# A change to a kernel

A Trainium2 kernel in Tile for eight cores. Each change is traced through the code before it is run; then its result is given, and at the end why.

## The inputs

From the reference program:

~~~python
D_MODEL = 1024
BATCH = 1
SEQ = 256
DEPTH = 2
D_MIX = D_MODEL
CONV_DIM = D_MIX // 4
CONV_K = 3
MLA_HEADS = 8
MLA_NOPE = 64
MLA_ROPE = 32
MLA_V = 64
MLA_Q_RANK = 384
MLA_KV_RANK = 256
LRU_DIM = D_MIX // 4
LRU_BLOCKS = 4
LRU_BW = LRU_DIM // LRU_BLOCKS
LRU_CONV_K = 4
LRU_C = 8.0
ROPE_THETA = 10000.0
Q_BLOCK = 128
D_FF = 3584
N_EXPERTS = 8
TOP_K = 2
N_DENSE = (DEPTH + 1) // 2
N_MOE = DEPTH // 2
DN_ALPHA = (2.0 * DEPTH) ** 0.25
DN_BETA = (8.0 * DEPTH) ** -0.25
LN_EPS = 1e-5
RMS_EPS = 1e-6
IN_SPLITS = (CONV_DIM, CONV_DIM, CONV_DIM, MLA_Q_RANK, MLA_KV_RANK, MLA_ROPE, LRU_DIM, LRU_DIM)
D_IN = sum(IN_SPLITS)
MIX_SPLITS = (CONV_DIM, MLA_HEADS * MLA_V, LRU_DIM)
kernel_name = "hymba_style_conv_mla_rglru_moe_encoder"
~~~

The reference program's inputs, by name, type and shape, before any split over the cores:

~~~text
x: bfloat16 [1, 256, 1024]
ln_in_g: bfloat16 [1024]
ln_in_b: bfloat16 [1024]
w_in: bfloat16 [2, 1024, 1952]
conv_w: bfloat16 [2, 3, 256]
q_norm_g: bfloat16 [2, 384]
w_uq: bfloat16 [2, 384, 768]
kv_norm_g: bfloat16 [2, 256]
w_ukv: bfloat16 [2, 256, 1024]
lru_conv_w: bfloat16 [2, 4, 256]
lru_conv_b: bfloat16 [2, 256]
lru_wa: bfloat16 [2, 2, 4, 64, 64]
lru_ba: bfloat16 [2, 2, 256]
lru_wi: bfloat16 [2, 2, 4, 64, 64]
lru_bi: bfloat16 [2, 2, 256]
lru_lam: bfloat16 [2, 2, 256]
mix_norm_g: bfloat16 [2, 1024]
w_out: bfloat16 [2, 1024, 1024]
ln1_g: bfloat16 [2, 1024]
ln1_b: bfloat16 [2, 1024]
dense_w_gate: bfloat16 [1, 1024, 3584]
dense_w_up: bfloat16 [1, 1024, 3584]
dense_w_down: bfloat16 [1, 3584, 1024]
moe_w_router: bfloat16 [1, 1024, 8]
moe_w_gate: bfloat16 [1, 8, 1024, 3584]
moe_w_up: bfloat16 [1, 8, 1024, 3584]
moe_w_down: bfloat16 [1, 8, 3584, 1024]
ln2_g: bfloat16 [2, 1024]
ln2_b: bfloat16 [2, 1024]
~~~

## The kernel

This version passes the check below. Parts that the changes do not touch are left out, as marked.

~~~python
import ml_dtypes
import numpy as np
from concourse import bass, mybir
F32 = mybir.dt.float32
F16 = mybir.dt.float16
BF16 = mybir.dt.bfloat16
I32 = mybir.dt.int32
ALU = mybir.AluOpType
AF = mybir.ActivationFunctionType
AX = mybir.AxisListType
GROUPS = [list(range(8))]
ALL8 = ("core_a", "core_b", "hbm")
ALPHA = float((2.0 * 2) ** 0.25)
SCALE = float(96 ** -0.5)
def input_shard_spec():
    return {
        "x": (None, ALL8, None),
        "conv_w": (None, None, ALL8),
        "w_uq": (None, None, ALL8),
        "w_ukv": (None, None, ALL8),
        "lru_wa": (None, None, ("core_a", "core_b"), None, "hbm"),
        "lru_wi": (None, None, ("core_a", "core_b"), None, "hbm"),
# ... lines 23 to 48 left out
def kernel(tc, ins, outs):
    nc = tc.nc
    V, S, G, T, Q = nc.vector, nc.scalar, nc.gpsimd, nc.tensor, nc.sync
    out = outs[0]
    cnp, hnp, bnp = _consts()
    cdr = nc.inline_tensor(cnp, "k_const_f32")
    hdr = nc.inline_tensor(hnp, "k_const_f16")
    bdr = nc.inline_tensor(bnp, "k_const_bf16")
    pid, gpid = Q.partition_id(), G.partition_id()
    own32 = pid * 32
    oth32 = (pid // 2) * 64 + (32 - (pid % 2) * 32)
    def sync_dep(a, b):
        tc.add_manual_dep(
            a.ins, b.ins.name,
            mybir.DependencyInfo(mybir.DependencyClass.Sync, mybir.DependencyReason.DATA),
            reason="pacing",
        )
    from contextlib import ExitStack
    with ExitStack() as es:
        wp = es.enter_context(tc.sbuf_pool(name="wp", bufs=1))
        cp = es.enter_context(tc.sbuf_pool(name="cp", bufs=1))
        bk = es.enter_context(tc.sbuf_pool(name="bk", bufs=1))
        pp = es.enter_context(tc.psum_pool(name="pp", bufs=7))
        pw = es.enter_context(tc.psum_pool(name="pw", bufs=1))
        def ps(dt=F32, n=512):
            return pp.tile([128, n], dt, name="psb", tag="psb")
        mxs = ExitStack()
        wk = mxs.enter_context(tc.sbuf_pool(name="mx", bufs=1))
        def r128(ap):
            return ap.rearrange("(k c) -> k c", c=128)
        xin = cp.tile([32, 1024], BF16, name="xin")
        Q.dma_start(out=xin[:], in_=ins["x"][0])
        identb = cp.tile([128, 128], BF16, name="identb")
        Q.dma_start(out=identb[:], in_=bdr[:, :])
        cones = cp.tile([128, 128], F32, name="cones")
        V.memset(cones[:], 1.0 / 1024)
        pr0 = cp.tile([16, 128], BF16, name="pr0")
        S.dma_start(out=pr0[0:8, :], in_=r128(ins["ln_in_g"][:]))
        S.dma_start(out=pr0[8:16, :], in_=r128(ins["ln_in_b"][:]))
        identh = cp.tile([128, 128], F16, name="identh")
        ones1 = cp.tile([128, 128], F32, name="ones1")
        it16 = cp.tile([128, 256], F16, name="it16")
        iota, tri16 = it16[:, 0:128], it16[:, 128:256]
        rope = wk.tile([128, 512], F32, name="rope")
        ropeo = wk.tile([64, 32], F32, name="ropeo")
        pr = cp.tile([128, 128], BF16, name="pr", tag="pr")
        pr2 = cp.tile([48, 128], BF16, name="pr2")
        epsb = cp.tile([128, 3], F32, name="epsb")
        for i, v in enumerate((1e-5, 1e-6, 1e-18)):
            V.memset(epsb[:, i:i + 1], v)
        V.memset(rope[0:64, 0:256], SCALE)
        V.memset(pr[:], 0.0)
        V.memset(pr2[:], 0.0)
        state = {"gate": None}
        def gate(*insts):
            state["gate"] = insts
        def ld(out_ap, in_ap, q=None):
            d = (q or Q).dma_start(out=out_ap, in_=in_ap)
            for g_ in state["gate"] or ():
                sync_dep(d, g_)
            return d
        W = [dict() for _ in range(2)]
        def load_lat(l, parts=(0, 1)):
            win = ins["w_in"][l].rearrange("(k p) c -> p k c", p=128)
            W[l].setdefault("lat", [])
            for i in parts:
                t = wp.tile([128, 4, 704], BF16, name="lat%d_%d" % (l, i), tag="D%d" % (3 + i))
                ld(t[:, :, 0:672], win[:, 4 * i:4 * i + 4, 768:1440], Q)
                W[l]["lat"].append(t)
        def swap_rope(l):
            for t in W[l]["lat"]:
                for i in (G.tensor_copy(t[:, :, 672:688], t[:, :, 656:672]), G.tensor_copy(t[:, :, 688:704], t[:, :, 640:656])):
                    if l:
                        sync_dep(i, state["ln"])
        def load_mixer(l, mid=None):
            w = W[l]
            win = ins["w_in"][l].rearrange("(k p) c -> p k c", p=128)
            z = w["z"] = wk.tile([128, 8, 224], BF16, name="z%d" % l)
            uq_ = w["uq"] = wk.tile([128, 3, 128], BF16, name="uq%d" % l)
            w["ukv"] = wk.tile([128, 2, 128], BF16, name="ukv%d" % l)
            hb = ((pid if l else gpid) % 2) * 32
            def small():
                for nm in ("lru_wa", "lru_wi"):
                    t = wk.tile([96, 2, 32], BF16, name=nm + str(l))
                    w[nm] = t
                    G.memset(t[:], 0.0)
                    src = ins[nm][l, :, 0].rearrange("d r c -> r d c")
                    for r, o in ((0, hb), (64, 32 - hb)):
                        d = ld(t[r:r + 32], src[bass.ds(o, 32)], None if l else G)
                        if not l:
                            sync_dep(d, state["ln"])
                        yield
            w["small"] = small()
            for j, o in ((4, own32 + 1696), (6, oth32 + 1696), (0, own32), (1, own32 + 256), (2, own32 + 512), (3, own32 + 1440)):
                if j == 1 and mid:
                    mid()
                ld(z[:, :, 32 * j:32 * j + 32], win[:, :, bass.ds(o, 32)])
                if j == 0 and mid:
                    for _ in w["small"]:
                        pass
            ld(uq_[:, :, 0:96], ins["w_uq"][l].rearrange("(k p) c -> p k c", p=128))
            ld(w["ukv"][:], ins["w_ukv"][l].rearrange("(k p) c -> p k c", p=128))
            G.tensor_copy(z[:, :, 160:192], z[:, :, 128:160])
            G.tensor_copy(uq_[:, :, 96:112], uq_[:, :, 80:96])
            G.tensor_copy(uq_[:, :, 112:128], uq_[:, :, 64:80])
        def load_wout(l, halves=(0, 1), mid=None):
            wo = ins["w_out"][l]
            W[l].setdefault("out", [])
            for i in halves:
                t = wp.tile([128, 4, 1024], BF16, name="wout%d_%d" % (l, i), tag="D%d" % (5 + i))
                W[l]["out"].append(t)
                if i == 0 and mid:
                    mid(t)
                    continue
                sm_ = W[l]["small"]
                ld(t[0:64], wo[256 + 256 * i:512 + 256 * i].rearrange("(r p) d -> p r d", p=64))
                next(sm_, None)
                next(sm_, None)
                ld(t[64:96], wo[128 * i:128 * i + 128].rearrange("(r p) d -> p r d", p=32))
                next(sm_, None)
                ld(t[96:128], wo[768 + 128 * i:896 + 128 * i].rearrange("(r p) d -> p r d", p=32))
                next(sm_, None)
        load_lat(0)
        swap_rope(0)
        Q.dma_start(out=rope[64:96, :], in_=cdr[64:96, 0:512])
        for j, o in ((0, own32), (2, oth32)):
            lcw_ = ins["lru_conv_w"][:, :, :].rearrange("l k c -> (l k) c")
            Q.dma_start(out=pr2[0:8, 32 * j:32 * j + 32], in_=lcw_[:, bass.ds(o, 32)])
            Q.dma_start(out=pr2[8:10, 32 * j:32 * j + 32], in_=ins["lru_conv_b"][:, bass.ds(o, 32)])
        Q.dma_start(out=ropeo[:], in_=cdr[0:64, bass.ds(own32, 32)])
        for j, nm in enumerate(("lru_ba", "lru_bi", "lru_lam")):
            G.dma_start(out=pr2[10 + 2 * j:12 + 2 * j, 0:64], in_=ins[nm][:, :, :].rearrange("l d c -> l (d c)"))
        G.dma_start(out=pr2[16:22, 64:96], in_=ins["conv_w"][:, :, :].rearrange("l k c -> (l k) c"))
        G.dma_start(out=pr2[32:38, :], in_=ins["q_norm_g"][:, :].rearrange("l (k c) -> (l k) c", c=128))
        G.dma_start(out=pr2[38:42, :], in_=ins["kv_norm_g"][:, :].rearrange("l (k c) -> (l k) c", c=128))
        def late_params():
            for i, nm in enumerate(("ln1_g", "ln1_b", "ln2_g", "ln2_b")):
                ld(pr[16 + 16 * i:32 + 16 * i, :], ins[nm][:, :].rearrange("l (k c) -> (l k) c", c=128))
                yield
            for l in range(2):
                mg = ins["mix_norm_g"][l]
                rows = pr[90 + 8 * l:98 + 8 * l, :]
                ld(rows[:, 0:64], mg[256:768].rearrange("(r c) -> r c", c=64))
                yield
                ld(rows[:, 64:96], mg[0:256].rearrange("(r c) -> r c", c=32))
                yield
                ld(rows[:, 96:128], mg[768:1024].rearrange("(r c) -> r c", c=32))
                yield
        def transpose_params(after):
            pt_ps = ps(BF16, 1024)
            t = T.transpose(pt_ps[0:128, 0:128], pr[:], identb[:])
            order(t, after)
            V.tensor_copy(pt[:], pt_ps[:, 0:128])
            return t
        wr = cp.tile([128, 8, 8], BF16, name="wr")
        gmask16 = cp.tile([128, 128], BF16, name="gmask16")
        G.tensor_copy(identh[:], identb[:])
        G.memset(gmask16[:], 0.0)
        for a, b, n in ((0, 64, 512), (64, 96, 256), (96, 128, 256)):
            G.memset(gmask16[a:b, a:b], 1.0 / n)
        qmask = cp.tile([128, 128], F32, name="qmask")
        gb4 = wk.tile([4, 2, 2, 128], BF16, name="gb4")
        sel = wk.tile([4, 32, 4], BF16, name="sel")
        gbq = cp.tile([128, 2, 256], BF16, name="gbq")
        gq, bq = gbq[:, 0], gbq[:, 1]
        gsrc = ins["moe_w_gate"][0, 0].rearrange("(k p) c -> p k c", p=128)
        usrc = ins["moe_w_up"][0, 0].rearrange("(k p) c -> p k c", p=128)
        dsrc = ins["moe_w_down"][0, 0].rearrange("(j p) c -> p j c", p=128)
        dgu = wp.tile([128, 8, 896], BF16, name="dgu", tag="D0")
        dd = wp.tile([128, 4, 1024], BF16, name="dd", tag="D2")
        V.memset(dd[64:128, 3], 0.0)
        mg_t, mu_t = {}, {}
        def load_ff(which, j, pool=None):
            ts, src, nm = ((mg_t, gsrc, "mg"), (mu_t, usrc, "mu"))[which]
            t = (pool or wp).tile([128, 8, 512], BF16, name="%s%d" % (nm, j))
            ts[j] = t
            for hf in range(2):
                ld(t[:, 4 * hf:4 * hf + 4, :], src[:, 4 * hf:4 * hf + 4, 512 * j:512 * j + 512])
        pt = cp.tile([128, 128], F32, name="pt")
        pt2 = cp.tile([128, 48], F32, name="pt2")
        pin = cp.tile([128, 16], F32, name="pin")
        x0 = wk.tile([128, 8, 32], F32, name="x0", tag="uu")
        dgc = wk.tile([96, 4, 96], F16, name="dgc")
        dgs = wk.tile([96, 3, 32], F16, name="dgs")
        def load_x0():
            xp_ = ps(BF16, 1024)
            for k in range(8):
                xi = T.transpose(xp_[:, 32 * k:32 * k + 32], xin[:, 128 * k:128 * k + 128], identb[0:32, 0:32])
            warm(3, xi)
            V.tensor_copy(x0[:].rearrange("p k t -> p (k t)"), xp_[:, 0:256])
        def load_pin(after, mm):
            pp_ = ps(BF16, 1024)
            t = T.transpose(pp_[:, 0:16], pr0[:], identb[0:16, 0:16])
            order(t, mm)
            order(S.copy(pin[:], pp_[:, 0:16]), after)
            return t
        def params(mm, dve):
            order(V.tensor_copy(pr2[0:10, 32:64], pr2[0:10, 0:32]), dve)
            pt_ps = ps(BF16, 1024)
            order(T.transpose(pt_ps[0:128, 0:48], pr2[:], identb[0:48, 0:48]), mm)
            V.tensor_copy(pt2[:], pt_ps[:, 0:48])
            build_taps(0, V)
        def build_taps(l, eng):
            for e, t, r, n, o, m in ((G, dgc, slice(0, 96), 4, 4 * l, 96), (eng, dgs, slice(64, 96), 3, 16 + 3 * l, 32)):
                e.tensor_tensor(t[r], identb[r, r].unsqueeze(1).to_broadcast([m, n, m]), pt2[r, o:o + n].unsqueeze(2).to_broadcast([m, n, m]), ALU.mult)
        LN_EPS, RMS_EPS, TINY = (epsb[:, i:i + 1] for i in range(3))
        table = {"ins": None}
        wps = pw.tile([128, 512], F32, name="wps")
        def warm(n, after=None):
            for _ in range(n):
                m = T.matmul(wps[:], identb[:], identb[:].unsqueeze(1).to_broadcast([128, 4, 128]), start=True, stop=True)
                if after is not None:
                    order(m, after)
                after = m
            return after
        def order(a, b):
            tc.add_manual_dep(
                a.ins, b.ins.name,
                mybir.DependencyInfo(mybir.DependencyClass.NoSync, mybir.DependencyReason.DATA),
                reason="activation table order",
            )
        def use_table(name, after=()):
            p = S.preload_act_table_set(name)
            for a in after:
                order(p, a)
            if table["ins"] is not None:
                order(p, table["ins"])
            table["ins"] = p
        def act(*a, **k):
            i = S.activation(*a, **k)
            if table["ins"] is not None:
                order(i, table["ins"])
            return i
        def power(dst, src, eps, p, scale=1.0):
            act(dst, src, AF.Ln, bias=eps, scale=scale)
            return act(dst, dst, AF.Exp, scale=p)
        LNT, TANHT = "natural_log_exp_and_others", "exp_and_others"
        use_table(LNT)
        ones_d = cones[:]
        V.memset(ones1[:], 1.0)
        cosT, sinT = rope[0:96, 0:256], rope[64:96, 256:512]
        coso, sino = ropeo[0:32, :], ropeo[32:64, :]
        sp = cp.tile([64, 8], F32, name="sp")
        def decay_rates():
            lam = pt2[0:64, 14:16]
            nl, e, w1, d1, ln, mk = (cp.tile([64, 2], F32, name="sp%d" % i) for i in range(6))
            S.activation(nl[:], lam, AF.Abs)
            act(e[:], nl[:], AF.Exp, scale=-1.0)
            V.tensor_scalar(out=w1[:], in0=e[:], scalar1=1.0, scalar2=None, op0=ALU.add)
            last = act(ln[:], w1[:], AF.Ln)
            def rest(after):
                order(V.tensor_scalar(out=d1[:], in0=w1[:], scalar1=1.0, scalar2=None, op0=ALU.subtract), after)
                V.tensor_scalar(out=mk[:], in0=d1[:], scalar1=0.0, scalar2=None, op0=ALU.is_equal)
                order(V.tensor_add(ln[:], ln[:], mk[:]), after)
                V.tensor_add(d1[:], d1[:], mk[:])
                V.reciprocal(d1[:], d1[:])
                V.tensor_mul(ln[:], ln[:], d1[:])
                V.tensor_mul(ln[:], ln[:], e[:])
                order(V.tensor_scalar(out=nl[:], in0=lam, scalar1=-1.0, scalar2=0.0, op0=ALU.mult, op1=ALU.max), after)
                V.tensor_add(ln[:], ln[:], nl[:])
                V.tensor_scalar(out=sp[:, 0:2], in0=ln[:], scalar1=2.0, scalar2=None, op0=ALU.mult)
                V.tensor_scalar(out=sp[:, 6:8], in0=ln[:], scalar1=-4.0, scalar2=None, op0=ALU.mult)
                order(V.tensor_scalar(out=sp[:, 2:6], in0=pt2[0:64, 10:14], scalar1=0.5, scalar2=None, op0=ALU.mult), after)
            state["rest"] = rest
            return last
        xall = cp.tile([128, 2, 8, 128], F16, name="xall", tag="ex0")
        def xk(k):
            return xall[:, k // 4, :, 32 * (k % 4):32 * (k % 4) + 32]
        yall = wk.tile([128, 8, 32], F16, name="yall")
        def xchg(dst, src, stream, **kw):
            with tc.collective(replica_groups=GROUPS, shared_outs=[dst[:]], sems=1, stream=stream) as cc:
                inc = cc.remote_dma_broadcast_einops(dst[:], src[:], remote_sem=cc.sems[0], **kw)
                cc.wait_inc(cc.sems[0], inc, acquire=[dst[:]])
        def xchg_list(items, stream):
            with tc.collective(replica_groups=GROUPS, shared_outs=[d[:] for d, _, _ in items], sems=len(items), stream=stream) as cc:
                incs = [cc.remote_dma_broadcast_einops(d, s_, remote_sem=sem, **kw) for (d, s_, kw), sem in zip(items, cc.sems)]
                for (d, _, _), inc, sem in zip(items, incs, cc.sems):
                    cc.wait_inc(sem, inc, acquire=[d[:]])
        def xchg2(dsts, srcs, stream, **kw):
            xchg_list([(d, s_, kw) for d, s_ in zip(dsts, srcs)], stream)
        def bc(ap, shape, axis):
            return ap.unsqueeze(axis).to_broadcast(shape)
        HALVES = (slice(0, 4), slice(4, 8))
        def layer_norm(r, g, b, nm, make=None, then=None, planes=None, mid=None, hot=0, router=False, split=False):
            st = bk.tile([128, 2, 2, 33], F32, name="ln_st")
            if router:
                V.memset(st[:, :, :, 32:33], 0.0)
            sq = bk.tile([128, 8, 32], F32, name="ln_sq")
            p_ = ps()
            n = 33 if router else 32
            if router:
                state["rp"] = rp = ps()
            parts = HALVES if make else (slice(0, 8),)
            for h, ks in enumerate(parts):
                if make:
                    make(h)
                sqi = S.activation(sq[:, ks], r[:, ks], AF.Square)
                V.tensor_reduce(out=st[:, h, 0, 0:32], in_=r[:, ks].rearrange("p k t -> p t k"), axis=AX.X, op=ALU.add)
                V.tensor_reduce(out=st[:, h, 1, 0:32], in_=sq[:, ks].rearrange("p k t -> p t k"), axis=AX.X, op=ALU.add)
            for h in range(len(parts)):
                if router:
                    for k in range(4 * h, 4 * h + 4):
                        T.matmul(rp[0:32, 0:8], r[:, k, :], wgc[:, k, :], start=(k == 0), stop=(k == 7))
                    if h:
                        for i in range(4):
                            T.matmul(p_[0:32, 33 * (i % 2) + 32:33 * (i % 2) + 33], st[:, i // 2, i % 2, 0:32], cones[:, 0:1], start=False, stop=False)
                si = T.matmul(p_[:, 0:2 * n], ones_d, st[:, h, :, 0:n], start=(h == 0), stop=(h == len(parts) - 1))
            if mid:
                si = mid(sqi, si)
            warm(hot, si)
            m2 = bk.tile([128, 2, 33], F32, name="ln_m2")
            S.activation(m2[:, 0, 0:n], p_[:, 0:n], AF.Square)
            V.tensor_tensor(m2[:, 1, 0:n], p_[:, n:2 * n], m2[:, 0, 0:n], ALU.subtract)
            rs = bk.tile([128, 33], F32, name="ln_rs")
            state["rs"] = rs
            last = power(rs[:, 0:n], m2[:, 1, 0:n], LN_EPS, -0.5)
            if then:
                use_table(then, [last])
            c = bk.tile([128, 8, 32], F32, name="ln_c")
            sh, shh = [128, 8, 32], [128, 4, 32]
            V.tensor_tensor(c[:], r[:], bc(p_[:, 0:32], sh, 1), ALU.subtract)
            V.tensor_tensor(c[:], c[:], bc(g, sh, 2), ALU.mult)
            xh = bk.tile([128, 8, 32], F16, name="xh", bufs=2)
            for ks in HALVES:
                V.tensor_tensor(c[:, ks], c[:, ks], bc(rs[:, 0:32], shh, 1), ALU.mult)
            for h, ks in enumerate(HALVES):
                state["ln"] = V.tensor_tensor(xh[:, ks], c[:, ks], bc(b[:, ks], shh, 2), ALU.add)
            if router:
                return None, xh
            if split:
                xchg2([xall[:, h] for h in range(2)], [xh[:, ks].rearrange("p k t -> p (k t)") for ks in HALVES], "x", repeat="R p f -> S p R f")
            else:
                xchg2([xall[:]], [xh[:].rearrange("p k t -> p (k t)")], "x", repeat="R p (h f) -> S p h R f", sizes=dict(h=2))
            xo = bk.tile([128, 8, 32], F32, name="x_" + nm, tag="xres", bufs=2)
            state["ln"] = V.tensor_tensor(xo[:], c[:], bc(b, sh, 2), ALU.add)
            return xo, xh
        def mixer(l, x, xh, after_x, after_l, after_y, pre=None):
            w = W[l]
            gate(state["ln"])
            after_x()
            planes = (xh,)
            if l == 0:
                xl = wk.tile([128, 8, 32], F16, name="xl")
# ... lines 392 to 405 left out
            st = wk.tile([128, 2, 32], F32, name="lat_st")
            sq = wk.tile([128, 5, 32], F32, name="lat_sq", tag="uu")
# ... lines 408 to 416 left out
            rs = wk.tile([128, 2, 32], F32, name="lat_rs")
            last = [power(rs[:].rearrange("p a t -> p (a t)"), p_[:, 0:64], RMS_EPS, -0.5)]
            if pre:
                last.append(pre())
            use_table(TANHT, last)
            ln_ = wk.tile([128, 168], F32, name="lat_n", tag="rt")
            lw = wk.tile([128, 168], F16, name="lw%d" % l, tag="lw")
# ... lines 424 to 429 left out
            kr = wk.tile([32, 2, 32], F32, name="kr")
# ... lines 431 to 436 left out
            lall = [wk.tile([128, 8, 168], F16, name="lh%d" % l, tag="lh")]
            srcs = [lw]
            if l == 0:
                V.tensor_copy(lw[:], ln_[:])
                lo = wk.tile([128, 168], F16, name="lo")
                lwi = V.tensor_sub(lo[:], ln_[:], lw[:])
                lall.append(wk.tile([128, 8, 168], F16, name="ll"))
                srcs.append(lo)
                state["rest"](lwi)
            xchg2([t[:] for t in lall], [t[:] for t in srcs], "l", repeat="R p f -> S p R f")
            gate(lwi)
            after_l()
            lv = [t[:, :, 0:160].rearrange("p r (b t) -> p r b t", b=5) for t in lall]
# ... lines 450 to 454 left out
            Y = wk.tile([128, 256], F16, name="Y")
            t1, t2, t3, t5, t6 = (wk.tile([128, 256], F32, name="mt%d" % i) for i in range(5))
            A = wk.tile([96, 260], F16, name="A")
            xp = wk.tile([96, 260], F16, name="xp")
# ... lines 459 to 467 left out
            xc16 = wk.tile([96, 256], F16, name="xc16")
# ... lines 469 to 481 left out
            uu = wk.tile([64, 256], F32, name="uu", tag="uu")
# ... lines 483 to 506 left out
                    T.matmul(kq[:, q], identh[:, rows], lall[pl][:, :, 160:168], start=(q == 0 and pl == 0), stop=(q == 3 and pl == npl - 1))
            for dst, rows, c0, c1 in ((qps, slice(0, 96), 0, 96), (sws, slice(64, 96), 96, 128)):
                n = 0
                for v in lv:
                    for k in range(3):
                        T.matmul(dst[rows, 0:256], w["uq"][:, k, c0:c1], v[:, :, k, :], start=(n == 0), stop=(n == 3 * npl - 1))
                        n += 1
            kvc = wk.tile([128, 2, 8, 32], F16, name="kvc")
            for k in range(2):
                G.tensor_copy(kvc[:, k], lv[0][:, :, 3 + k, :])
            for tb in range(2):
                for k in range(2):
                    vi = T.matmul(vps[:, 64 * tb:64 * tb + 64], kvc[:, k, 4 * tb:4 * tb + 4, :].rearrange("p r t -> p (r t)"), w["ukv"][:, k, 64:128], start=(k == 0), stop=(k == 1))
            Kt = wk.tile([96, 256], F32, name="Kt", tag="Kt")
            Qt = wk.tile([96, 256], F32, name="Qt")
            rt = wk.tile([96, 256], F32, name="rt", tag="rt")
            V.tensor_copy(Kt[:], kps[0:96, 0:256])
            use_table(LNT, th)
            power(sq2, sv, TINY[0:64], 0.5, scale=1.0 / 16)
            qti = V.tensor_tensor(Qt[:], qps[0:96, 0:256], cosT, ALU.mult)
            rti = V.tensor_tensor(rt[64:96], sws[64:96, 0:256], sinT, ALU.mult)
            qadd = V.tensor_add(Qt[64:96], Qt[64:96], rt[64:96])
            if l:
                order(late[0], qadd)
            else:
                order(late[0], qti)
                order(rti, late[0])
            vs = wk.tile([128, 2, 64], F16, name="vs")
            S.copy(vs[:].rearrange("p a d -> p (a d)"), vps[:, 0:128])
            order(V.tensor_mul(uu[:], uu[:], sq2), qadd)
            h0, h1 = t5[96:128, 0:256], t6[96:128, 0:256]
            order(gli, late[0])
            scan = V.tensor_tensor_scan(h0, aa[0:32, :], uu[0:32, :], 0.0, ALU.mult, ALU.add)
            mx = wk.tile([128, 2], F32, name="mx")
            sm = wk.tile([128, 2], F32, name="sm")
            dgm = wk.tile([128, 2, 128], F16, name="dgm")
            P = [wk.tile([128, 256], F16, name="P%d" % b) for b in range(2)]
            warm(2, vi)
            scs = [ps() for _ in range(2)]
            for b in range(2):
                si = T.matmul(scs[b][:, 0:256], Qt[:, 128 * b:128 * b + 128], Kt[:], start=True, stop=True)
                mxi = V.tensor_reduce(out=mx[:, b:b + 1], in_=scs[b][:, 0:256], axis=AX.X, op=ALU.max, negate=True)
                if l:
                    order(scan, mxi)
                else:
                    order(mxi, scan)
                act(P[b][:], scs[b][:, 0:256], AF.Exp, bias=mx[:, b:b + 1], accum_out=sm[:, b:b + 1])
            warm(6, si)
            scan2 = V.tensor_tensor_scan(h1[:, ::-1], aa[32:64, ::-1], uu[32:64, ::-1], 0.0, ALU.mult, ALU.add)
            order(scan2, mxi)
            for b in range(2):
                ri = V.reciprocal(sm[:, b:b + 1], sm[:, b:b + 1])
                order(ri, scan if l else scan2)
                dgi = V.tensor_scalar(out=dgm[:, b], in0=identh[:], scalar1=sm[:, b:b + 1], scalar2=None, op0=ALU.mult)
            if l:
                order(scan2, dgi)
            else:
                order(gli, dgi)
            E = V if l else G
            E.tensor_tensor(h0, h0, h1, ALU.add)
            yl = E.tensor_tensor(Y[96:128, :], h0, gl[96:128, :], ALU.mult)
            PT = [wk.tile([128, 256], F16, name="PT%d" % b) for b in range(2)]
            yp = ps()
            for kb in range(2):
                ptp = ps()
                for b in range(2):
                    T.matmul(ptp[:, 128 * b:128 * b + 128], P[b][:, 128 * kb:128 * kb + 128], dgm[:, b], start=True, stop=True)
                if kb or l:
                    S.copy(PT[kb][:], ptp[:, 0:256])
                else:
                    V.tensor_copy(PT[kb][:], ptp[:, 0:256])
            for kb in range(2):
                ypj = ypi = T.matmul(yp[0:64, 0:256], vs[:, kb], PT[kb][:], start=(kb == 0), stop=(kb == 1))
            yi = V.tensor_copy(Y[0:64, :], yp[0:64, 0:256])
            if l == 0:
                ypi = transpose_params(ypi)
            warm(8 if l else 6, ypi)
            xchg(yall, Y, "y", rearrange="R p (S t) -> S p R t")
            ysq = wk.tile([128, 8, 32], BF16, name="ysq", tag="rt")
            yg = wk.tile([128, 8, 32], F32, name="yg", tag="Kt")
            S.activation(ysq[:], yall[:], AF.Square)
            gate(ypj)
            after_y()
            G.tensor_tensor(yg[:], yall[:], bc(pt[:, 90 + 8 * l:98 + 8 * l], [128, 8, 32], 2), ALU.mult)
            p_ = ps()
            for r in range(8):
                yqi = T.matmul(p_[:, 0:32], gmask16[:], ysq[:, r], start=(r == 0), stop=(r == 7))
            warm(5, yqi)
            yv = wk.tile([128, 32], F32, name="yv")
            power(yv[:], p_[:, 0:32], RMS_EPS, -0.5)
            yn = wk.tile([128, 8, 32], F16, name="yn")
            V.tensor_tensor(yn[:], yg[:], bc(yv[:], [128, 8, 32], 1), ALU.mult)
            op = [ps() for _ in range(2)]
            for b in range(8):
                for r in range(8):
                    oi = T.matmul(op[b // 4][:, 32 * (b % 4):32 * (b % 4) + 32], w["out"][r // 4][:, r % 4, 128 * b:128 * b + 128], yn[:, r, :], start=(r == 0), stop=(r == 7))
            warm(2, oi)
            res = bk.tile([128, 8, 32], F32, name="res")
            def make(h):
                V.scalar_tensor_tensor(out=res[:, HALVES[h]].rearrange("p k t -> p (k t)"), in0=x[:, HALVES[h]].rearrange("p k t -> p (k t)"), scalar=ALPHA, in1=op[h][:, 0:128], op0=ALU.mult, op1=ALU.add)
            return layer_norm(res, pt[:, 16 + 8 * l:24 + 8 * l], pt[:, 32 + 8 * l:40 + 8 * l], "a%d" % l, make, then=TANHT, hot=6 if l else 12, router=bool(l), split=True)
        fall = [cp.tile([128, 8, 128], F16, name="fall%d" % i, tag="ex1%d" % i) for i in range(2)]
        def scatter(pt16):
            xchg2([f[:].rearrange("p r (b t) -> p r b t", b=4) for f in fall], [pt16[:, ks] for ks in HALVES], "f", rearrange="R p b (S t) -> S p R b t")
        def silu_mul(dst, g, u, tmp):
            i = act(tmp, g, AF.Tanh, scale=0.5)
            V.scalar_tensor_tensor(out=tmp, in0=tmp, scalar=1.0, in1=g, op0=ALU.add, op1=ALU.mult)
            V.scalar_tensor_tensor(out=dst, in0=tmp, scalar=0.5, in1=u, op0=ALU.mult, op1=ALU.mult)
            return i
        md = {}
        def load_down(i, a=0, b=4):
            if i == 0 and i not in md:
                t = wp.tile([128, 2, 4, 1024], BF16, name="md01", tag="D0")
                md[0], md[1] = t[:, 0], t[:, 1]
            if i not in md:
                md[i] = wp.tile([128, 4, 1024], BF16, name="md%d" % i, tag="D%d" % i)
            for h in range(a, b, 2):
                e = min(h + 2, b)
                ld(md[i][:, h:e], dsrc[:, 4 * i + h:4 * i + e, :])
        load_x0()
        x, xh = layer_norm(x0, pin[:, 0:8], pin[:, 8:16], "in", planes=1, mid=load_pin, hot=6)
        half = []
        wo0 = ins["w_out"][0]
        def after_gate():
            gate(state["ln"])
            load_wout(0, (0,), half.append)
            ld(half[0][64:96], wo0[0:128].rearrange("(r p) d -> p r d", p=32))
        load_mixer(0, after_gate)
        units = [(ts, src, nm, j, k) for j in range(5) for ts, src, nm in ((mg_t, gsrc, "mg"), (mu_t, usrc, "mu")) for k in range(8)]
        def load_next(n):
            n = int(2 * n)
            while n and units:
                ts, src, nm, j, k = units[0]
                if k == 0:
                    ts[j] = wp.tile([128, 8, 512], BF16, name="%s%d" % (nm, j))
                m = min(2, n, 8 - k)
                ld(ts[j][:, k:k + m, :], src[:, k:k + m, 512 * j:512 * j + 512])
                del units[:m]
                n -= m
        def seg0x():
            load_next(1.5)
        def seg0l():
            small = late_params()
            def some(n):
                for _ in range(n):
                    next(small, None)
            ld(half[0][96:128], wo0[768:896].rearrange("(r p) d -> p r d", p=32))
            ld(dgu[:, :, 0:448], ins["dense_w_gate"][0].rearrange("(k p) c -> p k c", p=128))
            some(4)
            ld(half[0][0:64], wo0[256:512].rearrange("(r p) d -> p r d", p=64))
            some(2)
            t = wp.tile([128, 4, 1024], BF16, name="wout0_1", tag="D6")
            W[0]["out"].append(t)
            ld(t[0:64], wo0[512:768].rearrange("(r p) d -> p r d", p=64))
            some(2)
            some(1)
            ld(t[64:96], wo0[128:256].rearrange("(r p) d -> p r d", p=32))
            some(1)
            ld(t[96:128], wo0[896:1024].rearrange("(r p) d -> p r d", p=32))
            some(1)
            load_next(1.5)
        def seg0y():
            ld(dgu[:, :, 448:896], ins["dense_w_up"][0].rearrange("(k p) c -> p k c", p=128))
            ld(dd[:, 0:3], ins["dense_w_down"][0][0:384].rearrange("(k p) c -> p k c", p=128))
            ld(dd[0:64, 3], ins["dense_w_down"][0][384:448])
            load_lat(1, (0,))
            load_next(0.5)
        def segE():
            ld(wr[:], ins["moe_w_router"][0].rearrange("(k p) e -> p k e", p=128))
            load_lat(1, (1,))
            swap_rope(1)
            load_mixer(1)
            load_wout(1, (0,))
            load_next(3)
            for i, nm in enumerate(("ln2_g", "ln2_b")):
                ld(gb4[:, i], ins[nm][1].rearrange("(f q c) -> q f c", f=2, q=4))
        def segF():
            load_wout(1, (1,))
            load_next(3)
            ld(it16[:], hdr[:, :])
            ld(qmask[:], cdr[:, 512:640])
        def seg1x():
            load_next(3)
        def seg1l():
            load_next(13)
        wrf, wgc = (bk.tile([128, 8, 8], F32, name=n) for n in ("wrf", "wgc"))
        s2, rsum = (bk.tile([128, 16], F32, name=n) for n in ("s2", "rsum"))
        sh88 = [128, 8, 8]
        def router_weights():
            rw = ps()
            T.matmul(rw[:, 0:16], ones1[:], rsum[:], start=True, stop=True)
            S.copy(s2[:], rw[:, 0:16])
            G.tensor_tensor(wgc[:], wgc[:], bc(s2[:, 0:8], sh88, 1), ALU.subtract)
        def seg1y():
            load_next(13)
        x, xh = mixer(0, x, xh, seg0x, seg0l, seg0y, decay_rates)
        gate(state["ln"])
        segE()
        build_taps(1, G)
        G.tensor_tensor(wgc[:], wr[:], bc(pt[:, 24:32], sh88, 2), ALU.mult)
        G.tensor_tensor(wrf[:], wr[:], bc(pt[:, 40:48], sh88, 2), ALU.mult)
        V.tensor_reduce(out=rsum[:, 0:8], in_=wgc[:].rearrange("p k e -> p e k"), axis=AX.X, op=ALU.add)
        V.tensor_scalar(out=rsum[:, 0:8], in0=rsum[:, 0:8], scalar1=1.0 / 1024, scalar2=None, op0=ALU.mult)
        V.tensor_reduce(out=rsum[:, 8:16], in_=wrf[:].rearrange("p k e -> p e k"), axis=AX.X, op=ALU.add)
        hT = bk.tile([128, 4, 256], F16, name="hT", tag="xt")
        G.memset(hT[64:128, 3], 0.0)
        gub = [ps() for _ in range(4)]
        blk = {}
        tmps = [wk.tile([128, 256], F32, name="ft%d" % c, tag=t) for c, t in enumerate(("Kt", "rt", "Qt", "Y"))]
        def ff_up(b, *js):
            for i, j in enumerate(js):
                blk[j] = gub[b][:, 256 * i:256 * i + 256]
            for ks in (range(4), range(4, 8)):
                for i, j in enumerate(js):
                    for k in ks:
                        T.matmul(blk[j], dgu[:, k, 128 * j:128 * j + 128], xk(k), start=(k == 0 and i == 0), stop=(k == 7 and i == len(js) - 1))
        def ff_silu(c):
            m = 128 if c < 3 else 64
            i = act(tmps[c][0:m], blk[c][0:m], AF.Tanh, scale=0.5)
            V.scalar_tensor_tensor(out=tmps[c][0:m], in0=tmps[c][0:m], scalar=1.0, in1=blk[c][0:m], op0=ALU.add, op1=ALU.mult)
            return i
        def ff_mul(q):
            r = slice(64 * (q % 2), 64 * (q % 2) + 64)
            ur = slice(64 - 64 * (q % 2), 128 - 64 * (q % 2))
            V.scalar_tensor_tensor(out=hT[r, q // 2], in0=tmps[q // 2][r], scalar=0.5, in1=blk[(q + 7) // 2][ur], op0=ALU.mult, op1=ALU.mult)
        ff_up(0, 0, 3)
        last = ff_silu(0)
        ff_mul(0)
        last = ff_silu(3)
        for c in (1, 2):
            ff_up(c, c, 3 + c)
            last = ff_silu(c)
            ff_mul(2 * c - 1)
            ff_mul(2 * c)
        ff_up(3, 6)
        ff_mul(5)
        ff_mul(6)
        use_table(LNT, [last])
        router_weights()
        part = bk.tile([128, 8, 256], F16, name="part")
        dps = [ps() for _ in range(4)]
        fi = []
        def ff_down(b, c):
            o = 256 * (b % 2)
            return T.matmul(dps[b // 2][:, o:o + 256], dd[:, c, 128 * b:128 * b + 128], hT[:, c], start=(c == 0 and b % 2 == 0), stop=(c == 3 and b % 2 == 1))
        for c in range(2):
            for b in range(8):
                ff_down(b, c)
        for b2 in range(4):
            for i in range(2):
                ff_down(2 * b2 + i, 2)
                di = ff_down(2 * b2 + i, 3)
            for i in range(2):
                fi_ = (V.tensor_copy if i else S.copy)(part[:, 2 * b2 + i], dps[b2][:, 256 * i:256 * i + 256])
                fi.append(fi_)
        scatter(part)
        warm(6, di)
        gate(*fi)
        segF()
        fsum = [ps() for _ in range(2)]
        res = bk.tile([128, 8, 32], F32, name="res")
        for h in range(2):
            for r in range(8):
                if h and not r:
                    warm(2, fs)
                fs = T.matmul(fsum[h][:, 0:128], identh[:], fall[h][:, r, :], start=(r == 0), stop=(r == 7))
        V.tensor_copy(sel[:], identb[0:4, 0:4].unsqueeze(1).to_broadcast([4, 32, 4]))
        gbp = ps()
        gbi = T.matmul(gbp[:], sel[:].rearrange("p t q -> p (t q)"), gb4[:].rearrange("p i f c -> p (i f c)"), start=True, stop=True)
        order(gbi, fs)
        S.copy(gbq[:].rearrange("p i c -> p (i c)"), gbp[:])
        warm(2, gbi)
        def make(h):
            V.scalar_tensor_tensor(out=res[:, HALVES[h]].rearrange("p k t -> p (k t)"), in0=x[:, HALVES[h]].rearrange("p k t -> p (k t)"), scalar=ALPHA, in1=fsum[h][:, 0:128], op0=ALU.mult, op1=ALU.add)
        x, xh = layer_norm(res, pt[:, 48:56], pt[:, 64:72], "b0", make, hot=6)
        x, xh = mixer(1, x, xh, seg1x, seg1l, seg1y)
        mxs.close()
        wk = lk = es.enter_context(tc.sbuf_pool(name="lk", bufs=1, reuse_waits="tile"))
        lg = wk.tile([32, 8], F32, name="lg")
        V.scalar_tensor_tensor(out=lg[:], in0=state["rp"][0:32, 0:8], scalar=state["rs"][0:32, 32:33], in1=s2[0:32, 8:16], op0=ALU.mult, op1=ALU.add)
        tp = [ps(F16, 1024) for _ in range(2)]
        for k in range(8):
            ti_ = T.transpose(tp[k // 4][0:32, 128 * (k % 4):128 * (k % 4) + 128], xh[:, k, :], identh[:])
        warm(7, ti_)
        xt = bk.tile([32, 1024], F16, name="xt", tag="xt")
        x1i = S.copy(xt[:, 0:512], tp[0][0:32, 0:512])
        m8 = wk.tile([32, 8], F32, name="m8")
        V.max(m8[:], lg[:])
        nm1 = wk.tile([32, 2], F32, name="nm1")
        nmi = V.tensor_scalar(out=nm1[:, 0:1], in0=m8[:, 0:1], scalar1=-1.0, scalar2=None, op0=ALU.mult)
        ee = wk.tile([32, 16], F32, name="ee")
        x2i = V.tensor_copy(xt[:, 512:1024], tp[1][0:32, 0:512])
        order(x2i, nmi)
        order(x1i, act(ee[:, 0:8], lg[:], AF.Exp, bias=nm1[:, 0:1]))
        gates = wk.tile([32, 8], F32, name="gates")
        eei = V.scalar_tensor_tensor(out=ee[:, 8:16], in0=lg[:], scalar=m8[:, 1:2], in1=ee[:, 0:8], op0=ALU.is_ge, op1=ALU.mult, accum_out=nm1[:, 1:2])
        order(eei, x2i)
        V.reciprocal(nm1[:, 1:2], nm1[:, 1:2])
        gi = V.tensor_scalar(out=gates[:], in0=ee[:, 8:16], scalar1=nm1[:, 1:2], scalar2=None, op0=ALU.mult)
        C = cp.tile([128, 2], F32, name="C")
        ones16 = cp.tile([128, 128], F16, name="ones16", tag="pr")
        V.memset(ones16[:], 1.0)
        xg = cp.tile([128, 2, 2, 512], F16, name="xg", tag="ex0")
        xchg_list([(C[:], gates[:], dict(rearrange="R (a h) S -> S (R a) h", sizes=dict(h=2)))] + [
            (xg[:, i], xt[:, 512 * i:512 * i + 512], dict(repeat="R (a h) c -> S (R a) h c", sizes=dict(h=2))) for i in range(2)], "l")
        gate(gi, x1i)
        xq = cp.tile([128, 256], F16, name="xq")
        load_next(40)
        for j in (5, 6):
            load_ff(0, j, lk)
# ... lines 817 to 824 left out
        M = wk.tile([128, 2], F32, name="M")
        M16 = wk.tile([128, 2], F16, name="M16")
# ... lines 827 to 831 left out
        slot = wk.tile([128, 8], F32, name="slot")
        V.tensor_copy(slot[:, 4:8], sp_[:, 0:4])
        cnt = wk.tile([128, 1], I32, name="cnt")
# ... lines 835 to 840 left out
        pout = bk.tile([128, 2, 2, 512], F16, name="pout", tag="part")
        s01 = wk.tile([128, 2, 128], F16, name="s01")
        sg = wk.tile([128, 2, 128], F16, name="sg")
        xe = wk.tile([128, 8, 128], F16, name="xe")
        GT = wk.tile([128, 2, 128], F16, name="GT")
# ... lines 846 to 862 left out
        fe = bk.tile([128, 1024], F16, name="fe", tag="xt")
        def add_rows(o, d):
            S.copy(fe[:, o:o + 512], d[:])
            for h in range(2):
                dp = ps()
                T.matmul(dp[:], GT[:, h], fe[:, o:o + 512], start=True, stop=True)
                dst = pout[:, o // 512, h, :]
                V.tensor_add(dst, dst, dp[:])
        hts = [cp.tile([128, 8, 128], F16, name="hta%d" % i, tag="ex1%d" % i) for i in range(2)]
        hts += [wk.tile([128, 8, 128], F16, name="htb"), wk.tile([128, 4, 128], F16, name="htc")]
        def experts(n):
            for j2 in range(14):
# ... lines 875 to 880 left out
                tmp = bk.tile([128, 256], F32, name="ftmp", tag="ftmp", bufs=2)
# ... lines 882 to 885 left out
            dt_ = [bk.tile([128, 4, 128], F16, name="dt%d" % i, tag=t) for i, t in enumerate(("ln_sq", "ln_c"))]
            def down(i, b, js=range(4)):
                for j in (4 * i + a for a in js):
                    T.matmul(acc[b // 2][:, 128 * (b % 2):128 * (b % 2) + n], md[i][:, j % 4, 128 * b:128 * b + 128], hts[j // 8][:, j % 8, 0:n], start=(j == 0 and b % 2 == 0), stop=(j == 27 and b % 2 == 1))
            def to_rows(g):
                tps = ps(F16, 1024)
                for b in (2 * g, 2 * g + 1):
                    T.transpose(tps[0:n, 128 * (b % 2):128 * (b % 2) + 128], dt_[g // 2][:, b % 4, 0:n], identh[:])
                (V.tensor_copy if g % 2 else S.copy)(fe[0:n, 256 * g:256 * g + 256], tps[0:n, 0:256])
            def to_tokens(g):
                for h in range(2):
                    dp = ps()
                    T.matmul(dp[:, 0:256], GT[0:n, h], fe[0:n, 256 * g:256 * g + 256], start=True, stop=True)
                    (V.tensor_copy if h else S.copy)(pout[:, g // 2, h, 256 * (g % 2):256 * (g % 2) + 256], dp[:, 0:256])
# ... lines 900 to 913 left out
        def overflow():
            route(2)
            d0, d1 = ps(), ps()
            hs = bk.tile([128, 512], F16, name="hs", tag="ln_sq")
            hT2 = bk.tile([128, 4, 128], F16, name="hT2", tag="ln_c")
            for j in range(7):
# ... lines 920 to 923 left out
                for hf in range(2):
                    tmp = bk.tile([128, 256], F32, name="ftmp", tag="ftmp", bufs=2)
# ... lines 926 to 949 left out
        fall = [cp.tile([128, 8, 128], F16, name="fin%d" % i, tag="ex1%d" % i) for i in range(2)]
        xchg2([t[:] for t in fall], [pout[:, f] for f in range(2)], "f", rearrange="R (S a) h (q c) -> S (a h q) R c", sizes=dict(q=4))
        st2 = wk.tile([128, 10], F32, name="st2")
        use_table(LNT, [S.copy(st2[:, 8:9], pout[:, 0, 0, 0:1])])
        rq = bk.tile([128, 256], F32, name="res")
        sqq = bk.tile([128, 256], F32, name="ln_sq")
        mp = ps()
        cols = [slice(128 * f, 128 * f + 128) for f in range(2)]
        tot = bk.tile([128, 256], F32, name="tot", tag="ln_c")
        for f in range(2):
            u = bk.tile([128, 4, 32], F32, name="tot_u%d" % f)
# ... lines 961 to 974 left out
        yq = bk.tile([128, 256], F32, name="ln_c")
        order(V.scalar_tensor_tensor(out=yq[:], in0=rq[:], scalar=mean, in1=gq, op0=ALU.subtract, op1=ALU.mult), vi)
        power(rstd, nvar, LN_EPS, -0.5, scale=-1.0)
        ob = bk.tile([128, 256], BF16, name="ob", tag="xt")
        of = cp.tile([128, 2, 2, 512], BF16, name="of", tag="ex0")
# ... lines 980 to 985 left out
~~~

## The check

Each version is built for the chip and then run in the instruction-level simulator with its race detector on. The run must end, and the outputs must be finite and agree with the reference within bounds. A version can fail by a data race, a semaphore race, a deadlock, NaN or inf, wrong values, a read of memory that it has not written, or a refusal by the build. The simulator fills memory that was never written with NaN and refuses most reads of bytes that still belong to an earlier tile. Tile gives a tile its slot at its first write; tiles of one tag take their slots in the order in which the code first writes them, while other ready work may be reordered; a deadlock over slots is found when the kernel is built.

## Change 1, to the kernel above

~~~diff
--- before.py
+++ after.py
@@ -171,6 +171,10 @@
         load_lat(0)
         swap_rope(0)
         Q.dma_start(out=rope[64:96, :], in_=cdr[64:96, 0:512])
+        half = []
+        wo0 = ins["w_out"][0]
+        load_wout(0, (0,), half.append)
+        ld(half[0][64:96], wo0[0:128].rearrange("(r p) d -> p r d", p=32))
         for j, o in ((0, own32), (2, oth32)):
             lcw_ = ins["lru_conv_w"][:, :, :].rearrange("l k c -> (l k) c")
             Q.dma_start(out=pr2[0:8, 32 * j:32 * j + 32], in_=lcw_[:, bass.ds(o, 32)])
@@ -625,13 +629,7 @@
                 ld(md[i][:, h:e], dsrc[:, 4 * i + h:4 * i + e, :])
         load_x0()
         x, xh = layer_norm(x0, pin[:, 0:8], pin[:, 8:16], "in", planes=1, mid=load_pin, hot=6)
-        half = []
-        wo0 = ins["w_out"][0]
-        def after_gate():
-            gate(state["ln"])
-            load_wout(0, (0,), half.append)
-            ld(half[0][64:96], wo0[0:128].rearrange("(r p) d -> p r d", p=32))
-        load_mixer(0, after_gate)
+        load_mixer(0, lambda: gate(state["ln"]))
         units = [(ts, src, nm, j, k) for j in range(5) for ts, src, nm in ((mg_t, gsrc, "mg"), (mu_t, usrc, "mu")) for k in range(8)]
         def load_next(n):
             n = int(2 * n)
@@ -651,19 +649,17 @@
                 for _ in range(n):
                     next(small, None)
             ld(half[0][96:128], wo0[768:896].rearrange("(r p) d -> p r d", p=32))
+            ld(half[0][0:64], wo0[256:512].rearrange("(r p) d -> p r d", p=64))
             ld(dgu[:, :, 0:448], ins["dense_w_gate"][0].rearrange("(k p) c -> p k c", p=128))
-            some(4)
-            ld(half[0][0:64], wo0[256:512].rearrange("(r p) d -> p r d", p=64))
             some(2)
             t = wp.tile([128, 4, 1024], BF16, name="wout0_1", tag="D6")
             W[0]["out"].append(t)
             ld(t[0:64], wo0[512:768].rearrange("(r p) d -> p r d", p=64))
+            some(3)
+            ld(t[64:96], wo0[128:256].rearrange("(r p) d -> p r d", p=32))
+            some(3)
+            ld(t[96:128], wo0[896:1024].rearrange("(r p) d -> p r d", p=32))
             some(2)
-            some(1)
-            ld(t[64:96], wo0[128:256].rearrange("(r p) d -> p r d", p=32))
-            some(1)
-            ld(t[96:128], wo0[896:1024].rearrange("(r p) d -> p r d", p=32))
-            some(1)
             load_next(1.5)
         def seg0y():
             ld(dgu[:, :, 448:896], ins["dense_w_up"][0].rearrange("(k p) c -> p k c", p=128))
@@ -682,7 +678,7 @@
                 ld(gb4[:, i], ins[nm][1].rearrange("(f q c) -> q f c", f=2, q=4))
         def segF():
             load_wout(1, (1,))
-            load_next(3)
+            load_next(2)
             ld(it16[:], hdr[:, :])
             ld(qmask[:], cdr[:, 512:640])
         def seg1x():
~~~

### Trace

1. The diff, hunk by hunk.
 - Hunk 1: `half`, `wo0`, `load_wout(0, (0,), half.append)` and the `[64:96]` load of that tile move up, between the `rope[64:96]` load and the `pr2` loads on Q (tile `wout0_0`, pool `wp`, tag `D5`).
 - Hunk 2: `after_gate` disappears; `load_mixer(0, ...)` now gets a lambda that only sets the gate.
 - Hunk 3: in `seg0l` the `half[0][0:64]` load goes ahead of the `dgu` load, and the `late_params` steps are spread 2, 3, 3, 2 between the `wout0_1` loads (tag `D6`).
 - Hunk 4: `segF` asks for `load_next(2)` instead of `load_next(3)`.
 No PSUM bank, semaphore argument or tile shape changes.

2. Hunk 1, names. `load_wout`, `ld`, `W` and `wp` are all defined before `load_lat(0)`. In `load_wout` with l = 0 and halves = (0,): `W[0].setdefault("out", [])`, then tile `wout0_0`, then the append, then `if i == 0 and mid:` with the bound method `half.append`, which is truthy, so `mid(t)` runs and `continue` skips the rest. Question: is `W[0]["small"]`, which `load_mixer` creates only later, read too early? The line `sm_ = W[l]["small"]` stands after the `continue`, so it is not reached on this call.

3. Hunk 1, the gate. `ld` loops over `state["gate"] or ()`; `state` is `{"gate": None}` here, so no dependency is added. The early load therefore has no pacing. Does it need one? Its source is an input, which no instruction writes. Its destination is the first tile of tag `D5`; the later ones are `wout1_0` in `segE` and, by `tag="D%d" % i`, `md5`. The first write of `wout0_0` remains first in code order, so there is no earlier holder to wait for, and `wp` was opened at the start with nothing beneath it being recycled. Shapes: `wo0[0:128]` with p = 32 gives [32, 4, 1024], as `half[0][64:96]` does. The old sync edge to `state["ln"]` is labelled "pacing", and no data flows along it to this load.

4. Does the load on Q delay something into a cycle? Q then carries the `pr2` and `ropeo` loads. The new DMA waits for nothing, so those behind it are only later. The consumers of `pr2` wait for their own tile accesses, which Tile orders. No cycle arises.

5. Hunk 2. In `load_mixer(0, mid)` the order of j is 4, 6, 0, 1, 2, 3. At j = 4 and 6 nothing special happens. After j = 0, `if j == 0 and mid` drains `w["small"]`; the lambda is truthy, so this still happens. Each of those four loads is made on G with `sync_dep(d, state["ln"])`, unchanged. At j = 1 the lambda runs `gate(state["ln"])` before the load, as the old function did first. `state["ln"]` was set by `layer_norm` of "in" and is evaluated at the call, to the same instruction. `gate` takes `*insts`, so the value stored is a one-element tuple, iterable in `ld`. What left the block was only the tile creation and one load, both placed in hunk 1.

6. Hunk 3, completeness of `wout0_0`. Its rows: 64:96 early, 96:128 and 0:64 in `seg0l`. `seg0l` is passed as `after_l` and runs inside mixer 0 before the `w["out"][r // 4]` matmuls are traced, so all 128 partitions are written before the read, and Tile orders the two. `W[0]["out"]` holds `wout0_0` first, then `t`, so `w["out"][0]` and `[1]` keep their meaning. `half` and `wo0` are kernel locals bound before `seg0l` runs.

7. Hunk 3, `wout0_1`. Rows 0:64, 64:96 and 96:128 all still have a load: `wo0[512:768]` with p = 64 gives r = 4, and the two p = 32 slices give r = 4. The tile's allocation point relative to `dgu` moves no tag order: `dgu` is alone in `D0` so far, `wout0_1` is first in `D6`.

8. Hunk 3, number of parameter steps. Question: do fewer calls drop a load? `late_params` yields 4 times in the first loop and 3 times for each of two layers: 10. The old calls were 4+2+2+1+1+1 = 11. The new ones are 2+3+3+2 = 10. Each `next` runs up to the next `yield`, and each `ld` precedes its `yield`. Trip 1 loads `ln1_g` into rows 16:32; trip 4 loads `ln2_b` into 64:80; trip 5 starts layer 0 at rows 90:98; trip 10 loads `rows[:, 96:128]` of layer 1 (98:106) and then yields. So the tenth step issues the last load, and the eleventh had only ended the generator. `transpose_params` is called after `after_l()`, so every `pr` load is traced ahead of its read. The remaining rows come from `V.memset(pr[:], 0.0)`.

9. Hunk 4, the count of expert units. There are 5 × 2 × 8 = 80. `n = int(2 * n)`, so the old requests were 3, 3, 1, 6, 6, 6, 26, 26 = 77, and `load_next(40)` took the last 3. Now `segF` takes 4 and the sum is 75.
 - First trip: 0 to 3 in `mg0` as 2 and 1.
 - Middle: `segF` starts at 13 (`mu0`, k = 5): m = 2 to 15, m = min(2, 2, 1) = 1 to 16, then k = 0 creates `mg1` and loads one, to 17. `seg1x` goes 17 to 23, `seg1l` to 49, `seg1y` to 75.
 - Last: `load_next(40)` starts at 75, which is `mu4` (72 to 79), k = 3; its tile was made at 72. It loads 2, 2 and 1, to 80.
 A unit's tile is created exactly when k = 0 is at the front, so no tile is made twice or missed.

10. Do later loads come too late for their readers? `load_next(40)` precedes `experts` and `overflow` in the code; their bodies are partly left out, but both are defined after it, so reads of `mg_t`/`mu_t` there follow in program order and Tile waits for the loads. The five remaining units carry `gate(gi, x1i)`, both traced already, so the edges point backwards. The mg/mu tiles live in `wp`, which stays open across `mxs.close()`, and their names and sizes are unchanged, so no SBUF total grows.

11. Weighing. No fault was found. The riskiest new access is the ungated early write of `wout0_0`; it closes because it is the first tile of `D5`, its source is a plain input, and its reader comes after all three row loads. The ten-step generator count closes by `ld` standing ahead of `yield`. The forecast is a pass.

Verdict before the run: it passes the check (chance of passing: 95 in 100).

### Result

The version passed the check.

## Why change 1 passed

A near version read memory that it had not written, or went out of bounds:

~~~text
concourse.bass_interp.WorkerFailure: Worker process crashed during simulation: 1 (exit code 1), 2 (exit code 1), 3 (exit code 1), 4 (exit code 1), 5 (exit code 1), 6 (exit code 1), 8 (exit code 1)
Worker 1 raised RuntimeError: Attempt to read data for sbuf tensor wout0_0_148 (id: 20) accessed memory that's partially uninitialized
(The other workers' errors are in this exception's `raised`, and on stderr.)
~~~

From that version to this one:

~~~diff
--- before.py
+++ after.py
@@ -650,5 +650,5 @@
                     next(small, None)
             ld(half[0][96:128], wo0[768:896].rearrange("(r p) d -> p r d", p=32))
-            ld(half[0][32:64], wo0[256:512].rearrange("(r p) d -> p r d", p=64)[32:64])
+            ld(half[0][0:64], wo0[256:512].rearrange("(r p) d -> p r d", p=64))
             ld(dgu[:, :, 0:448], ins["dense_w_gate"][0].rearrange("(k p) c -> p k c", p=128))
             some(2)
~~~

The easiest place to break was the tile `wout0_0`. Its `load_wout` call ends at `mid(t)` and `continue`, so no line of `load_wout` fills it; the kernel must write all 128 partitions by hand. Three loads now do so: `half[0][64:96]` beside the early `load_wout`, then `half[0][96:128]` and `half[0][0:64]` in `seg0l`. The row ranges 0:64, 64:96 and 96:128 leave no gap, and all three are traced before the matmuls that read `w["out"][r // 4]` over every partition.

The near version differs only in the line `ld(half[0][32:64], wo0[256:512].rearrange("(r p) d -> p r d", p=64)[32:64])`. Partitions 0 to 31 of the tile then have no writer. Its message, "Attempt to read data for sbuf tensor wout0_0_148 ... partially uninitialized", names that tile; the reader is likely one of the output-projection matmuls, since the message does not name the instruction. The deciding rule, that such a read of never-written bytes is refused, comes from the message and the check.

The early load is safe without a gate: its source is an input, and `wout0_0` is the first tile of tag `D5`. The parameter loads also stay complete, since 2+3+3+2 steps cover the ten yields of `late_params`.

On a chip. No chip run of this version is shown, and a pass in the simulator leaves that open.

The trace in hindsight. The forecast was right. Step 6 decided it: it listed rows 64:96, 96:128 and 0:64 and placed them before the matmuls, which is exactly what the near version lacks. Recounted: ten yields against 2+3+3+2; unit requests 77 before and 75 after, with `load_next(40)` taking the last 5; all hold. One side remark of step 10 is too wide: not every mg/mu tile lives in `wp`, since `load_ff(0, j, lk)` makes `mg5` and `mg6` in `lk`; the change does not touch those two, and the units that it shifts are in `wp`. Step 10 also leaned on the partly left-out bodies of `experts` and `overflow`, though their definitions print after `load_next(40)`. The pass settles, for the simulator, the doubts about the ungated early load and the shorter `segF` request.

To carry over. When a tile's loads are split by partition range and moved between places, add up the ranges against the rows the matmul reads, and count generator steps against its yields.
